# Attention query operands: high and low halves share one tile, with a pool of their own carved from the general unit pool

A Trainium2 kernel in Tile, reviewed for correctness before it was run.

## The reference

~~~python
import math
import jax, jax.numpy as jnp
from jax import lax
import numpy as np
D_MODEL = 1024
BATCH = 1
SEQ = 512
DEPTH = 2
MEM_LEN = 256
EPS = 1e-6
SSM_HEADS = 16
SSM_HEAD_DIM = 64
D_SSM = SSM_HEADS * SSM_HEAD_DIM
SSM_GROUPS = 4
SSM_STATE = 128
SSM_CONV = 4
SSM_CHUNK = 128
CONV_CH = D_SSM + 2 * SSM_GROUPS * SSM_STATE
MLA_HEADS = 16
QK_NOPE = 64
QK_ROPE = 32
V_DIM = 64
Q_LORA = 384
KV_LORA = 256
D_ATTN = MLA_HEADS * V_DIM
ROPE_THETA = 10000.0
Q_BLOCK = 128
D_MIX = D_SSM + D_ATTN
_O1 = D_SSM
_O2 = _O1 + CONV_CH
_O3 = _O2 + SSM_HEADS
_O4 = _O3 + Q_LORA
_O5 = _O4 + KV_LORA
D_IN = _O5 + QK_ROPE
IN_SPLITS = (_O1, _O2, _O3, _O4, _O5)
MEM_HEADS = 4
MEM_HEAD_DIM = D_MODEL // MEM_HEADS
D_FF = 2816
FFN_CONV = 3
kernel_name = "hymba_ssd_mla_memxattn_convffn"
def rmsnorm(x, g):
    xf = x.astype(jnp.float32)
    var = jnp.mean(xf * xf, axis=-1, keepdims=True)
    return (xf * lax.rsqrt(var + EPS) * g.astype(jnp.float32)).astype(x.dtype)
def causal_dwconv(x, w, b):
    k = w.shape[0]
    s = x.shape[1]
    xp = jnp.pad(x, ((0, 0), (k - 1, 0), (0, 0)))
    y = xp[:, 0:s] * w[0]
    for j in range(1, k):
        y = y + xp[:, j:j + s] * w[j]
    return y + b
def rope_tables(positions):
    inv_freq = 1.0 / (ROPE_THETA ** (jnp.arange(0, QK_ROPE, 2, dtype=jnp.float32) / QK_ROPE))
    ang = positions.astype(jnp.float32)[..., None] * inv_freq
    return jnp.cos(ang), jnp.sin(ang)
def apply_rope(t, cos, sin):
    half = t.shape[-1] // 2
    t1, t2 = t[..., :half], t[..., half:]
    out = jnp.concatenate([t1 * cos - t2 * sin, t2 * cos + t1 * sin], axis=-1)
    return out.astype(t.dtype)
def segsum_exp(a):
    t = a.shape[-1]
    cs = jnp.cumsum(a, axis=-1)
    diff = cs[..., :, None] - cs[..., None, :]
    mask = jnp.tril(jnp.ones((t, t), dtype=bool))
    return jnp.exp(jnp.where(mask, diff, -jnp.inf))
def ssd_scan(x, dt, a, bm, cm):
    out_dtype = x.dtype
    x = x.astype(jnp.float32)
    bm = bm.astype(jnp.float32)
    cm = cm.astype(jnp.float32)
    b, l, h, p = x.shape
    g, n = bm.shape[-2:]
    r = h // g
    c = l // SSM_CHUNK
    xd = (x * dt[..., None]).reshape(b, c, SSM_CHUNK, g, r, p)
    ad = jnp.moveaxis((dt * a).reshape(b, c, SSM_CHUNK, g, r), 2, -1)
    a_cs = jnp.cumsum(ad, axis=-1)
    bc = bm.reshape(b, c, SSM_CHUNK, g, n)
    cc = cm.reshape(b, c, SSM_CHUNK, g, n)
    lmat = segsum_exp(ad)
    cb = jnp.einsum('bclgn,bcsgn->bcgls', cc, bc)
    y_diag = jnp.einsum('bcgls,bcgrls,bcsgrp->bclgrp', cb, lmat, xd)
    decay_states = jnp.exp(a_cs[..., -1:] - a_cs)
    states = jnp.einsum('bclgn,bcgrl,bclgrp->bcgrpn', bc, decay_states, xd)
    chunk_decay = jnp.exp(a_cs[..., -1])
    def step(prev, inp):
        st, dec = inp
        return prev * dec[..., None, None] + st, prev
    init = jnp.zeros((b, g, r, p, n), jnp.float32)
    _, prev_states = lax.scan(step, init, (jnp.moveaxis(states, 1, 0), jnp.moveaxis(chunk_decay, 1, 0)))
    prev_states = jnp.moveaxis(prev_states, 0, 1)
    y_off = jnp.einsum('bclgn,bcgrpn,bcgrl->bclgrp', cc, prev_states, jnp.exp(a_cs))
    return (y_diag + y_off).reshape(b, l, h, p).astype(out_dtype)
def mla_attention(c_q, c_kv, k_rope, q_norm, w_uq, kv_norm, w_ukv, cos, sin):
    b, s, _ = c_q.shape
    q = (rmsnorm(c_q, q_norm) @ w_uq).reshape(b, s, MLA_HEADS, QK_NOPE + QK_ROPE)
    q_nope = q[..., :QK_NOPE]
    q_pe = apply_rope(q[..., QK_NOPE:], cos[:, :, None, :], sin[:, :, None, :])
    kv = (rmsnorm(c_kv, kv_norm) @ w_ukv).reshape(b, s, MLA_HEADS, QK_NOPE + V_DIM)
    k_nope, v = kv[..., :QK_NOPE], kv[..., QK_NOPE:]
    k_pe = apply_rope(k_rope, cos, sin)
    scale = (QK_NOPE + QK_ROPE) ** -0.5
    outs = []
    for i in range(s // Q_BLOCK):
        q0 = i * Q_BLOCK
        kend = q0 + Q_BLOCK
        sc = (jnp.einsum('bqhd,bkhd->bhqk', q_nope[:, q0:kend], k_nope[:, :kend])
              + jnp.einsum('bqhr,bkr->bhqk', q_pe[:, q0:kend], k_pe[:, :kend]))
        sc = sc.astype(jnp.float32) * scale
        mask = (q0 + jnp.arange(Q_BLOCK))[:, None] >= jnp.arange(kend)[None, :]
        pr = jax.nn.softmax(jnp.where(mask, sc, -jnp.inf), axis=-1).astype(v.dtype)
        outs.append(jnp.einsum('bhqk,bkhd->bqhd', pr, v[:, :kend]))
    return jnp.concatenate(outs, axis=1).reshape(b, s, D_ATTN)
def memory_attention(h, m, w_q, w_k, w_v, w_o):
    b, s, _ = h.shape
    ml = m.shape[1]
    q = (h @ w_q).reshape(b, s, MEM_HEADS, MEM_HEAD_DIM)
    k = (m @ w_k).reshape(b, ml, MEM_HEADS, MEM_HEAD_DIM)
    v = (m @ w_v).reshape(b, ml, MEM_HEADS, MEM_HEAD_DIM)
    sc = jnp.einsum('bqhd,bkhd->bhqk', q, k).astype(jnp.float32) * (MEM_HEAD_DIM ** -0.5)
    pr = jax.nn.softmax(sc, axis=-1).astype(v.dtype)
    o = jnp.einsum('bhqk,bkhd->bqhd', pr, v).reshape(b, s, D_MODEL)
    return o @ w_o
def conv_glu_ffn(h, w_up, conv_w, conv_b, w_down):
    u = causal_dwconv(h @ w_up, conv_w, conv_b)
    gate, val = u[..., :D_FF], u[..., D_FF:]
    return (jax.nn.silu(gate) * val) @ w_down
def setup_inputs(seed: int = 0) -> dict:
    key = jax.random.key(seed)
    ks = iter(jax.random.split(key, 64))
    def nrm(shape, scale):
        return jax.random.normal(next(ks), shape, jnp.float32) * scale
    def gain(shape):
        return 1.0 + nrm(shape, 0.02)
    L = DEPTH
    dt0 = jnp.exp(jax.random.uniform(next(ks), (L, SSM_HEADS), jnp.float32,
                                     math.log(1e-3), math.log(1e-1)))
    dt_bias = dt0 + jnp.log(-jnp.expm1(-dt0))
    a_log = jnp.log(jax.random.uniform(next(ks), (L, SSM_HEADS), jnp.float32, 1.0, 16.0))
    offsets = jax.random.randint(next(ks), (BATCH, 1), 0, 1024, dtype=jnp.int32)
    positions = offsets + jnp.arange(SEQ, dtype=jnp.int32)[None, :]
    return {
        "x": nrm((BATCH, SEQ, D_MODEL), 1.0),
        "mem": nrm((BATCH, MEM_LEN, D_MODEL), 1.0),
        "positions": positions,
        "norm_mix": gain((L, D_MODEL)),
        "w_in": nrm((L, D_MODEL, D_IN), D_MODEL ** -0.5),
        "ssm_conv_w": nrm((L, SSM_CONV, CONV_CH), SSM_CONV ** -0.5),
        "ssm_conv_b": nrm((L, CONV_CH), 0.02),
        "dt_bias": dt_bias,
        "a_log": a_log,
        "d_skip": 1.0 + nrm((L, SSM_HEADS), 0.1),
        "ssm_norm": gain((L, D_SSM)),
        "q_norm": gain((L, Q_LORA)),
        "w_uq": nrm((L, Q_LORA, MLA_HEADS * (QK_NOPE + QK_ROPE)), Q_LORA ** -0.5),
        "kv_norm": gain((L, KV_LORA)),
        "w_ukv": nrm((L, KV_LORA, MLA_HEADS * (QK_NOPE + V_DIM)), KV_LORA ** -0.5),
        "attn_out_norm": gain((L, D_ATTN)),
        "w_out": nrm((L, D_MIX, D_MODEL), D_MIX ** -0.5),
        "norm_mem_q": gain((L, D_MODEL)),
        "norm_mem_kv": gain((L, D_MODEL)),
        "w_mq": nrm((L, D_MODEL, D_MODEL), D_MODEL ** -0.5),
        "w_mk": nrm((L, D_MODEL, D_MODEL), D_MODEL ** -0.5),
        "w_mv": nrm((L, D_MODEL, D_MODEL), D_MODEL ** -0.5),
        "w_mo": nrm((L, D_MODEL, D_MODEL), D_MODEL ** -0.5),
        "norm_ffn": gain((L, D_MODEL)),
        "w_up": nrm((L, D_MODEL, 2 * D_FF), D_MODEL ** -0.5),
        "ffn_conv_w": nrm((L, FFN_CONV, 2 * D_FF), FFN_CONV ** -0.5),
        "ffn_conv_b": nrm((L, 2 * D_FF), 0.02),
        "w_down": nrm((L, D_FF, D_MODEL), D_FF ** -0.5),
        "final_norm": gain((D_MODEL,)),
    }
def reference(x, mem, positions, norm_mix, w_in, ssm_conv_w, ssm_conv_b, dt_bias, a_log,
              d_skip, ssm_norm, q_norm, w_uq, kv_norm, w_ukv, attn_out_norm, w_out,
              norm_mem_q, norm_mem_kv, w_mq, w_mk, w_mv, w_mo, norm_ffn, w_up,
              ffn_conv_w, ffn_conv_b, w_down, final_norm):
    b, s, _ = x.shape
    cos, sin = rope_tables(positions)
    for i in range(DEPTH):
        h = rmsnorm(x, norm_mix[i])
        proj = h @ w_in[i]
        z, xbc, dt_raw, c_q, c_kv, k_rope = jnp.split(proj, IN_SPLITS, axis=-1)
        xbc = jax.nn.silu(causal_dwconv(xbc, ssm_conv_w[i], ssm_conv_b[i]))
        xs = xbc[..., :D_SSM].reshape(b, s, SSM_HEADS, SSM_HEAD_DIM)
        bm = xbc[..., D_SSM:D_SSM + SSM_GROUPS * SSM_STATE].reshape(b, s, SSM_GROUPS, SSM_STATE)
        cm = xbc[..., D_SSM + SSM_GROUPS * SSM_STATE:].reshape(b, s, SSM_GROUPS, SSM_STATE)
        dt = jax.nn.softplus(dt_raw.astype(jnp.float32) + dt_bias[i].astype(jnp.float32))
        a = -jnp.exp(a_log[i].astype(jnp.float32))
        y = ssd_scan(xs, dt, a, bm, cm) + xs * d_skip[i][:, None]
        y_ssm = rmsnorm(y.reshape(b, s, D_SSM) * jax.nn.silu(z), ssm_norm[i])
        y_att = mla_attention(c_q, c_kv, k_rope, q_norm[i], w_uq[i], kv_norm[i], w_ukv[i], cos, sin)
        y_att = rmsnorm(y_att, attn_out_norm[i])
        x = x + jnp.concatenate([y_ssm, y_att], axis=-1) @ w_out[i]
        x = x + memory_attention(rmsnorm(x, norm_mem_q[i]), rmsnorm(mem, norm_mem_kv[i]),
                                 w_mq[i], w_mk[i], w_mv[i], w_mo[i])
        x = x + conv_glu_ffn(rmsnorm(x, norm_ffn[i]), w_up[i], ffn_conv_w[i], ffn_conv_b[i], w_down[i])
    return rmsnorm(x, final_norm)
_drawn_inputs = setup_inputs
def setup_inputs(seed=0):
    import zlib
    import numpy as np
    out = dict(_drawn_inputs(seed))
    spreads = {}
    factors = {'ssm_norm': 3.894,
     'q_norm': 4.565,
     'kv_norm': 2.734,
     'attn_out_norm': 3.502,
     'norm_mem_q': 8.0,
     'norm_mem_kv': 8.0,
     'norm_ffn': 3.595,
     'ffn_conv_b': 3.494,
     'final_norm': 2.738}
    for name, (base, spread) in spreads.items():
        noise = np.random.default_rng([zlib.crc32(name.encode()), seed]).standard_normal(out[name].shape)
        drawn = base * np.exp(spread * noise) if base else spread * noise
        out[name] = __import__('jax').numpy.asarray(drawn.astype(out[name].dtype))
    for name, factor in factors.items():
        out[name] = (out[name] * factor).astype(out[name].dtype)
    return out
~~~

## The kernel before

This version passed the check below.

Parts that the change does not touch are left out, as marked.

~~~python
import math
from collections import deque
from contextlib import ExitStack
from itertools import chain
import numpy as np
import concourse.bass as bass
import concourse.tile as tile
from concourse import mybir
from concourse._compat import with_exitstack
F32 = mybir.dt.float32
F32R = mybir.dt.float32r
I32 = mybir.dt.int32
AF = mybir.ActivationFunctionType
ALU = mybir.AluOpType
PSUM = bass.MemoryType.PSUM
DRAM = bass.MemoryType.DRAM
P = 128
S = 512
NT = S // P
DM = 1024
KD = DM // P
L = 2
ML = 256
HEADS = 16
NG = 4
QL = 384
KVL = 256
DFF = 2816
NF = DFF // P
EPS = 1e-6
NEG = -1e30
SMALL = {}
def _small_layout():
    off = 0
    for name, n in (
        ("norm_mix", KD), ("norm_mem_q", KD), ("norm_mem_kv", KD), ("norm_ffn", KD),
        ("ssm_norm", KD), ("attn_out_norm", KD), ("q_norm", QL // P), ("kv_norm", KVL // P),
        ("conv_w", 4 * 16), ("conv_b", 16), ("ffn_w", 3 * 2 * NF), ("ffn_b", 2 * NF),
        ("d_skip", KD), ("dt_bias", HEADS), ("a_log", HEADS),
    ):
        SMALL[name] = (off, n)
        off += n
    return off
NSMALL = _small_layout()
NU = 64
UQ = (-1, 0, 1, -1, 2, 3, -1, 4, 5, -1, 6, 7)
@with_exitstack
def trunk(ctx: ExitStack, tc: tile.TileContext, t: dict, out: bass.AP):
    nc = tc.nc
    V, A, G, T = nc.vector, nc.scalar, nc.gpsimd, nc.tensor
    cp = ctx.enter_context(tc.tile_pool(name="const", bufs=1))
    sb = ctx.enter_context(tc.tile_pool(name="sb", bufs=1))
    ps = ctx.enter_context(tc.tile_pool(name="ps", bufs=1, space=PSUM))
    dr = ctx.enter_context(tc.tile_pool(name="dr", bufs=2, space=DRAM))
    ctx.enter_context(tc.manual_schedule(engines={mybir.EngineType.PE}))
    uid = [0]
    def new(tag, shape, bufs, dt=F32, pool=sb):
        uid[0] += 1
        return pool.tile(list(shape), dt, tag=tag, name=f"{tag}_{uid[0]}", bufs=bufs)
    def unit(dt=F32, shape=(P, S)):
        return new("u", shape, NU, dt)
    def bank():
        return new("ps", [P, S], 8, pool=ps)
    ORDER, FIRST, LAST = "SKVAMTQ", "VSKAMTQ", "SMAT"
    MEM_AT = (3, 5, 7, 9, 11, 13, 14, 15)
    UQ_AT = (0, 1, 2, 4, 5, 6, 8, 9, 10, 12)
    specs = []
    pending = deque()
    cursor = [0]
    raws = deque()
    def fetch(cuts=1):
        name, layer, idx, width, eng = specs[cursor[0]]
        cursor[0] += 1
        raw = new("wraw", [P, 1024], 2)
        cols = [slice(i * width // cuts, (i + 1) * width // cuts) for i in range(cuts)]
        raws.append(((name, layer, idx), cols, eng, raw))
        for c in cols:
            nc.sync.dma_start(raw[:, c], t[name][layer, idx][:, c])
            if cuts > 1:
                yield
    def issue(key, cols, eng, raw):
        hi = new("whi", [P, 1024], 3, F32R)
        lo = new("wlo", [P, 1024], 3, F32R)
        for c in cols:
            A.activation(hi[:, c], raw[:, c], AF.Copy)
            eng.tensor_tensor(lo[:, c], raw[:, c], hi[:, c].bitcast(F32), ALU.subtract)
        pending.append((key, hi, lo))
    def weights(name, layer, idx):
        while len(pending) < 2:
            while cursor[0] < len(specs) and len(raws) < 2:
                list(fetch())
            if not raws:
                break
            issue(*raws.popleft())
        key, hi, lo = pending.popleft()
        assert key == (name, layer, idx), (key, name, layer, idx)
        return hi, lo
    def plan(name, layer, idx, width=1024, eng=None):
        specs.append((name, layer, idx, width, eng or G))
    for layer in range(L):
        for i in (0, 1, 2, 3, 5, 4) + tuple(range(6, 6 + 6 * NG)):
            plan("w_in", layer, i, eng=V if layer == 0 and i < 2 else G)
        for nm, i, n in (("w_uv", 0, 1024), ("w_uq", 0, 768), ("w_uk", 0, 1024)):
            plan(nm, layer, i, n)
        for h in range(HEADS):
            for part in (FIRST if h == 0 else ORDER if h + 2 < HEADS else LAST):
                if part == "V" and h == 0:
                    plan("w_uv", layer, 1)
                elif part == "K" and h == 7:
                    plan("w_uk", layer, 1)
                elif part == "M" and h in MEM_AT:
                    plan("w_mk", layer, MEM_AT.index(h))
                elif part == "Q" and h in UQ_AT[::2]:
                    plan("w_uq", layer, UQ_AT.index(h) // 2 + 1, 768)
        for i in range(8):
            plan("w_mv", layer, i, eng=V if i % 2 else G)
        for i in range(16):
            plan("w_out", layer, i)
        for i in range(8):
            plan("w_mq", layer, i)
        for i in range(8):
            plan("w_mo", layer, i)
        for i in range(2 * NF):
            plan("w_up", layer, i)
        for m in range(KD):
            for i in range(3):
                plan("w_down", layer, 3 * m + i, 1024 if i < 2 else 768, eng=V if i == 1 else G)
    def split(hi, lo, src, scale=None, heng=None, leng=None):
        if scale is None:
            if heng is None:
                A.activation(hi, src, AF.Copy)
            else:
                heng.tensor_copy(hi, src)
            (leng or V).tensor_tensor(lo, src, hi.bitcast(F32), ALU.subtract)
        else:
            A.activation(hi, src, AF.Identity, scale=scale)
            V.scalar_tensor_tensor(lo, src, scale, hi.bitcast(F32), ALU.mult, ALU.subtract)
    def mm3(o, lh, ll, rh, rl, start, stop):
        T.matmul(o, lh, rh, start=start, stop=False)
        T.matmul(o, lh, rl, start=False, stop=False)
        T.matmul(o, ll, rh, start=False, stop=stop)
    xall = cp.tile([P, KD, S], F32, name="xall")
    xT = [xall[:, k] for k in range(KD)]
    small = cp.tile([P, L, NSMALL], F32, name="small")
    nc.sync.dma_start(small[:, 0], t["small"][:, 0])
    first = fetch(4)
    for k in range(KD):
        nc.sync.dma_start(xT[k], t["x"][k])
        if k % 2 == 0:
            next(first, None)
    list(fetch())
    rc = cp.tile([P, 3], F32, name="rc")
    posi = unit(I32)
    fin = cp.tile([P, KD], F32, name="fin")
    def par(layer, name, i, n=1):
        o, _ = SMALL[name]
        return small[:, layer, o + i:o + i + n]
    ones = cp.tile([P, P], F32, name="ones")
    G.memset(ones, 1.0)
    A.activation(new("tiny", [P, NT], 8)[:, 0:1], ones[:, 0:1], AF.Copy)
    ident = cp.tile([P, P], F32, name="ident")
    G.memset(ident, 0.0)
    G.affine_select(out=ident, in_=ident, compare_op=ALU.not_equal, fill=1.0, base=0,
                    pattern=[[-1, P]], channel_multiplier=1)
    triu = cp.tile([P, P], F32, name="triu")
    G.affine_select(out=triu, in_=ones, compare_op=ALU.is_ge, fill=0.0, base=0,
                    pattern=[[1, P]], channel_multiplier=-1)
    mask = cp.tile([P, S], F32, name="mask")
    G.memset(mask, 0.0)
    G.affine_select(out=mask[:, S - P:], in_=mask[:, S - P:], compare_op=ALU.is_ge, fill=NEG,
                    base=0, pattern=[[-1, P]], channel_multiplier=1)
    mhalf = cp.tile([P, NT], F32, name="mhalf")
    G.memset(mhalf, -0.5)
    quart = cp.tile([P, 1], F32, name="quart")
    G.memset(quart, math.pi / 2)
    half = cp.tile([P, L, 5 * 16 + KD], F32, name="half")
    o_cw = SMALL["conv_w"][0]
    o_sn = SMALL["ssm_norm"][0]
    o_al = SMALL["a_log"][0]
    nega = cp.tile([P, L, HEADS], F32, name="nega")
    vf = cp.tile([P, HEADS // 2, 3, 64], F32, name="vf")
    G.memset(vf[:, :, 1], 0.0)
    csc = cp.tile([P, S], F32, name="csc")
    css = cp.tile([P, S], F32, name="css")
    def load_rest():
        nc.sync.dma_start(rc, t["ropec"])
        nc.sync.dma_start(posi, t["positions"].partition_broadcast(P))
        for layer in range(1, L):
            nc.sync.dma_start(small[:, layer], t["small"][:, layer])
        nc.sync.dma_start(fin, t["final_norm"])
    def prepare():
        A.activation(nega, small[:, :, o_al:o_al + HEADS], AF.Exp)
        V.tensor_scalar(nega, nega, -1.0, None, ALU.mult)
        V.tensor_scalar(half[:, :, 0:80], small[:, :, o_cw:o_cw + 80], 0.5, None, ALU.mult)
        V.tensor_scalar(half[:, :, 80:], small[:, :, o_sn:o_sn + KD], 0.5, None, ALU.mult)
# ... lines 196 to 211 left out
    def rstd_cols(acc, n, pre=None, nt=NT):
        pt = bank()
        for c in range(nt):
            T.transpose(pt[:, c * P:(c + 1) * P], acc[:, c * P:(c + 1) * P], ident)
        v = new("tiny", [P, NT], 8)[:, :nt]
        V.tensor_reduce(v, pt.rearrange("p (c k) -> p c k", k=P)[:, :nt], mybir.AxisListType.X, ALU.add)
        if pre is not None:
            V.tensor_tensor(v, v, pre, ALU.mult)
            V.tensor_tensor(v, v, pre, ALU.mult)
        V.tensor_scalar(v, v, 1.0 / n, EPS, ALU.mult, ALU.add)
        r = new("rstd", [P, NT], 8)[:, :nt]
        G.tensor_tensor(r, v, mhalf[:, :nt], ALU.pow)
        if pre is not None:
# ... lines 225 to 235 left out
    class Squares:
        def __init__(self, n=S):
            self.acc, self.n = None, n
        def add(self, src, scale=1.0, eng=None):
            if self.acc is None:
                self.acc = unit()[:, :self.n]
                A.activation(self.acc, src, AF.Square, scale=scale)
            else:
                sq = unit()[:, :self.n]
                A.activation(sq, src, AF.Square, scale=scale)
                (eng or G).tensor_tensor(self.acc, self.acc, sq, ALU.add)
    class Hidden:
# ... lines 248 to 250 left out
        def add(self, k, squares=True, acc=None):
            self.h[k], self.l[k] = unit(F32R), unit(F32R)
            src = xT[k]
            if acc is not None:
                V.tensor_tensor(acc, acc, xT[k], ALU.add)
                src = acc
            split(self.h[k], self.l[k], src, par(self.layer, self.name, k))
            if acc is not None:
                A.copy(xT[k], acc)
            if squares:
                self.s.add(src)
    def proj(hid, wname, layer, idx):
        wh, wl = weights(wname, layer, idx)
# ... lines 264 to 271 left out
    rm = cp.tile([P, ML // P], F32, name="rm")
    rmb = cp.tile([P, ML], F32, name="rmb")
# ... lines 274 to 285 left out
    def mem_parts(layer, k2):
# ... lines 287 to 289 left out
        for k in range(2):
            split(h_[:, k], l_[:, k], mem["t"][k2][:, k], par(layer, "norm_mem_kv", 2 * k2 + k))
            mem["h"].append(h_[:, k])
            mem["l"].append(l_[:, k])
    for layer in range(L):
        cqr, cqh, cql, cqs = [], [], [], Squares()
        ckr, ckh, ckl, cks = [], [], [], Squares()
        N64 = NT * HEADS
        u, e, den, w = (new(f"dt{i}", [P, N64], 1) for i in range(4))
        dt = new("dt", [P, N64], 1)
        acs = new("acs", [P, N64], 1)
        nacs = new("nacs", [P, N64], 1)
        dtd = new("dtd", [P, N64], 1)
        cd = new("cd", [P, N64], 1)
        acsT = new("acsT", [N64, P], 1)
        scr = new("scr", [N64, P], 2, pool=dr)
        kpe = unit()
        def latent_q(i):
# ... lines 308 to 354 left out
        def front():
# ... lines 356 to 373 left out
            for i in range(3):
                V.scalar_tensor_tensor(cqr[i], cqr[i], par(layer, "q_norm", i), pq, ALU.mult, ALU.mult)
                h_, l_ = unit(F32R), unit(F32R)
                split(h_, l_, cqr[i])
                cqh.append(h_)
                cql.append(l_)
            yield
            pk = bcast(rk)
            for i in range(2):
                n_ = unit()
                V.scalar_tensor_tensor(n_, ckr[i], par(layer, "kv_norm", i), pk, ALU.mult, ALU.mult)
                h_, l_ = unit(F32R), unit(F32R)
                split(h_, l_, n_)
                ckh.append(h_)
                ckl.append(l_)
# ... lines 389 to 427 left out
        def ssd(g):
            R = [unit() for _ in range(4)]
            for h in range(4):
                A.dma_start(R[h], scr[16 * g + 4 * h:16 * g + 4 * h + 4].rearrange("a b -> (a b)").partition_broadcast(P))
            yield
            xs, bt, ct = results[g][0:2], results[g][2], results[g][3]
            ag, nag = acs[:, 16 * g:16 * g + 16], nacs[:, 16 * g:16 * g + 16]
            px = [bank(), bank()]
            for cc in range(2):
                for c in range(2):
                    for p_ in range(2):
                        o = (2 * c + p_) * P
                        T.transpose(px[cc][:, o:o + P], xs[p_][:, (2 * cc + c) * P:(2 * cc + c + 1) * P], ident)
            pc = bank()
            for c in range(NT):
                cl = slice(c * P, (c + 1) * P)
                T.matmul(pc[:, cl], bt[:, cl], ct[:, cl], start=True, stop=True)
            pbt = bank()
            for c in range(3):
                T.transpose(pbt[:, c * P:(c + 1) * P], bt[:, c * P:(c + 1) * P], ident)
            xd = []
            dtg = dt[:, 16 * g:16 * g + 16].rearrange("p (h c) -> p c h", c=NT)
            for cc in range(2):
                x_ = unit(shape=(P, 2, 4, 64))
                V.tensor_tensor(x_, px[cc].rearrange("p (c h d) -> p c h d", c=2, h=4),
                                dtg[:, 2 * cc:2 * cc + 2].unsqueeze(3).broadcast_to([P, 2, 4, 64]), ALU.mult)
                xd += [x_[:, 0], x_[:, 1]]
            btk = unit()
            A.copy(btk[:, :3 * P], pbt[:, :3 * P])
            xw = unit(shape=(P, 2, 4, 64))
            xdd = [xw[:, 0], xw[:, 1], unit(shape=(P, 4, 64))]
            dcg = dtd[:, 16 * g:16 * g + 16].rearrange("p (h c) -> p c h", c=NT)
            for c in range(3):
                V.tensor_tensor(xdd[c], px[c // 2][:, (c % 2) * 256:(c % 2) * 256 + 256].rearrange("p (h d) -> p h d", h=4),
                                dcg[:, c].unsqueeze(2).broadcast_to([P, 4, 64]), ALU.mult)
            E = []
            for p_ in range(2):
                e_ = unit()
                for j in range(2):
                    rw = slice(64 * j, 64 * j + 64)
                    A.activation(e_[rw], R[2 * p_ + j][rw], AF.Exp)
                E.append(e_)
            for h in range(4):
                D = R[h]
                G.affine_select(out=D, in_=D, compare_op=ALU.is_ge, fill=NEG, base=0,
                                pattern=[[0, NT], [1, P]], channel_multiplier=-1)
                for c in range(NT):
                    cl = slice(c * P, (c + 1) * P)
                    A.activation(D[:, cl], D[:, cl], AF.Exp, bias=nag[:, 4 * h + c:4 * h + c + 1])
                V.tensor_tensor(D, D, pc, ALU.mult)
            yield
            sw = unit(shape=(P, 2, 256))
            st = [sw[:, 0], sw[:, 1], unit(shape=(P, 256))]
            cdg = cd[:, 16 * g:16 * g + 16].rearrange("p (h c) -> p c h", c=NT)
            pst = [bank(), bank()]
            po = [pst[c // 2][:, (c % 2) * 256:(c % 2) * 256 + 256] for c in range(3)]
            for c in range(3):
                T.matmul(po[c], btk[:, c * P:(c + 1) * P], xdd[c].rearrange("p h d -> p (h d)"), start=True, stop=True)
            A.copy(st[0], po[0])
            for c in (1, 2):
                t_ = unit()[:, :256]
                V.tensor_tensor(t_.rearrange("p (h d) -> p h d", h=4), po[c - 1].rearrange("p (h d) -> p h d", h=4),
                                cdg[:, c].unsqueeze(2).broadcast_to([P, 4, 64]), ALU.mult)
                if c == 1:
                    V.tensor_tensor(po[c], po[c], t_, ALU.add)
                    A.copy(st[c], po[c])
                else:
                    V.tensor_tensor(st[c], po[c], t_, ALU.add)
            yield
            yield
            yds = [bank(), bank()]
            for p_ in range(2):
                for c in range(NT):
                    cl = slice(c * P, (c + 1) * P)
                    for j in range(2):
                        h = 2 * p_ + j
                        T.matmul(yds[p_][64 * j:64 * j + 64, cl], xd[c][:, h], R[h][:, cl], start=True, stop=True)
            for p_ in range(2):
                yd = yds[p_]
                yo = bank()
                for c in range(1, NT):
                    cl = slice(c * P, (c + 1) * P)
                    T.matmul(yo[:, cl], st[c - 1][:, p_ * P:(p_ + 1) * P], ct[:, cl], start=True, stop=True)
                V.tensor_tensor(E[p_][:, P:], yo[:, P:], E[p_][:, P:], ALU.mult)
                V.scalar_tensor_tensor(yd, xs[p_], par(layer, "d_skip", 2 * g + p_), yd, ALU.mult, ALU.add)
                V.tensor_tensor(yd[:, P:], yd[:, P:], E[p_][:, P:], ALU.add)
                y = unit()
                V.tensor_tensor(y, yd, results[g][4 + p_], ALU.mult)
                yss.add(y, 0.5)
                ys.append(y)
                yield
        att, atts = [None] * KD, Squares()
        sc = 1.0 / math.sqrt(96.0)
        NSET = 1
        kk = []
        def key_tiles():
            for s_ in range(NSET):
                d = {}
                for nm, r0 in (("a", 64), ("b", 0)):
                    kh_, kl_ = d[nm] = (unit(F32R), unit(F32R))
                    rr = slice(r0, r0 + 64)
                    A.copy(kh_[rr], kpe[rr])
                    V.tensor_tensor(kl_[rr], kpe[rr], kh_[rr].bitcast(F32), ALU.subtract)
                kk.append(d)
        vp = {}
        def values(hf):
            vh, vl = weights("w_uv", layer, hf)
            for c in range(NT):
                acc = bank()
                for k in range(2):
                    mm3(acc, ckh[k][:, c * P:(c + 1) * P], ckl[k][:, c * P:(c + 1) * P],
                        vh[:, k * S:(k + 1) * S], vl[:, k * S:(k + 1) * S], k == 0, k == 1)
                if c == NT - 1:
                    A.copy(vf[:, 4 * hf:4 * hf + 4, 0:3:2], acc.rearrange("p (h a d) -> p h a d", a=2, d=64))
                    yield
                    break
                a3 = acc.rearrange("p (h d) -> p h d", d=64)
                for b in range(2):
                    v_ = unit(F32R, (P, 4, 2, 64))
                    A.activation(v_[:, :, 0], a3[:, 4 * b:4 * b + 4], AF.Copy)
                    V.tensor_tensor(v_[:, :, 1], a3[:, 4 * b:4 * b + 4], v_[:, :, 0].bitcast(F32), ALU.subtract)
                    for h in range(4):
                        vp[c, 8 * hf + 4 * b + h] = v_[:, h].rearrange("p a d -> p (a d)")
                if c == 1:
                    yield
        uk = {}
        def keys(pr):
            if pr % 4 == 0:
                uk[0] = weights("w_uk", layer, pr // 4)
            ukh, ukl = uk[0]
            acc = bank()
            for k in range(2):
                o = (2 * (pr % 4) + k) * P
                mm3(acc, ukh[:, o:o + P], ukl[:, o:o + P], ckh[k], ckl[k], k == 0, k == 1)
            for nm, rows in (("a", slice(0, 64)), ("b", slice(64, 128))):
                kh_, kl_ = kk[pr % NSET][nm]
                A.activation(kh_[rows], acc[rows], AF.Copy)
                V.tensor_tensor(kl_[rows], acc[rows], kh_[rows].bitcast(F32), ALU.subtract)
        uq = {}
        qq = {}
        qpe = {}
        def query_tile(i):
            if i % 2 == 0:
                uq[0] = weights("w_uq", layer, i // 2)
            uqh, uql = uq[0]
            acc = bank()
            for k in range(3):
                o = (3 * (i % 2) + k) * P
                mm3(acc, uqh[:, o:o + P], uql[:, o:o + P], cqh[k], cql[k], k == 0, k == 2)
            return acc
        def query_rope(i):
            acc, sn = query_tile(i), bank()
            V.tensor_tensor(sn, acc, css, ALU.mult)
            V.tensor_tensor(acc, acc, csc, ALU.mult)
            ph, pl = new("qph", (P, 2, S), 1, F32R), new("qpl", (P, 2, S), 1, F32R)
            for j, src in enumerate((acc, sn)):
                split(ph[:, j], pl[:, j], src)
            qpe[0] = ph, pl
        def query_pair(i, pr):
            acc = query_tile(i)
            for j in range(2):
                qh, ql = unit(F32R), unit(F32R)
                rows, r0, s0 = slice(64 * j, 64 * j + 64), 64 - 64 * j, 32 * ((2 * pr + j) % 4)
                A.activation(qh[rows], acc[rows], AF.Copy)
                V.tensor_tensor(ql[rows], acc[rows], qh[rows].bitcast(F32), ALU.subtract)
                for dst, src in zip((qh, ql), qpe[0]):
                    for c in range(2):
                        nc.sync.dma_start(dst[r0 + 32 * c:r0 + 32 * c + 32].bitcast(F32),
                                          src[s0:s0 + 32, c].bitcast(F32))
                qq[2 * pr + j] = qh, ql
        def queries(h):
            if h in UQ_AT:
                i = UQ_AT.index(h) + 2
                if UQ[i] < 0:
                    query_rope(i)
                else:
                    query_pair(i, UQ[i])
        pp = {}
        def scores(h):
            qh, ql = qq.pop(h)
            kh_, kl_ = kk[(h // 2) % NSET]["ab"[h % 2]]
            rs = new("rs", [P, NT], 4)
            b01 = bank()
            banks = {3: bank(), 2: bank(), 1: b01[:, :2 * P], 0: b01[:, 2 * P:]}
            pr_ = {}
            for i in (3, 2, 1, 0):
                n = (i + 1) * P
                q_ = slice(i * P, n)
                s_ = banks[i]
                n = max(n, 2 * P)
                mm3(s_[:, :n], qh[:, q_], ql[:, q_], kh_[:, :n], kl_[:, :n], True, True)
            for i in (3, 2, 1, 0):
                n = (i + 1) * P
                s_ = banks[i]
                nm_ = new("nm", [P, 1], 8)
                V.tensor_tensor_reduce(s_[:, :n], s_[:, :n], mask[:, S - n:], -sc, 3e38,
                                       ALU.add, ALU.min, nm_)
                p_ = unit()
                A.activation(p_[:, :n], s_[:, :n], AF.Exp, bias=nm_, scale=-1.0, accum_out=rs[:, i:i + 1])
                V.reciprocal(rs[:, i:i + 1], rs[:, i:i + 1])
                G.tensor_scalar(p_[:, :n], p_[:, :n], rs[:, i:i + 1], 1.0, ALU.mult, ALU.mult)
                pr_[i] = p_
            pp[h] = pr_
        pt_ = {}
        def transposes(h):
            pr_ = pp.pop(h)
            pts = [bank(), bank(), bank()]
            ptj = [pts[0], pts[1][:, 0:384], pts[2][:, 0:256], pts[1][:, 384:512]]
            for jj in (0, 1, 3, 2):
                for i in range(jj, NT):
                    T.transpose(ptj[jj][:, (i - jj) * P:(i - jj + 1) * P], pr_[i][:, jj * P:(jj + 1) * P], ident)
            hl = []
            for b, n in ((0, S), (1, 3 * P)):
                h_, l_ = unit(F32R), unit(F32R)
                split(h_[:, :n], l_[:, :n], pts[b][:, :n])
                hl.append((h_, l_))
            f_ = new("f", [P, P], 3)
            A.copy(f_, pts[1][:, 3 * P:])
            b_ = unit(F32R)
            split(b_[:, :256], b_[:, 256:], pts[2][:, :256])
            hl.append((b_[:, :256], b_[:, 256:]))
            pt_[h] = hl, f_
        def attend(h):
            hl, f_ = pt_.pop(h)
            o_ = bank()
            for jj in range(3):
                n = S - jj * P
                for part in range(2):
                    T.matmul(o_[:, jj * P:], vp[jj, h], hl[jj][part][:, :n],
                             start=jj == 0 and part == 0, stop=jj == 2 and part == 1)
                if jj == 1:
                    T.matmul(o_[:, 3 * P:], vf[:, h // 2, h % 2:h % 2 + 2].rearrange("p a d -> p (a d)"), f_,
                             start=False, stop=False)
            if h % 2 == 0:
                att[h // 2] = unit()
            ao, j = att[h // 2], h % 2
            ol = unit()
            A.copy(ol[0:64], o_[64:128])
            V.tensor_tensor(ao[64 * j:64 * j + 64], o_[0:64], ol[0:64], ALU.add)
            if j:
                atts.add(ao)
        yh, yl = [None] * 16, [None] * 16
        rows = {}
        def mixed(i):
            src = ys[i] if i < 8 else att[i - 8]
            g_ = half[:, layer, 80 + i:81 + i] if i < 8 else par(layer, "attn_out_norm", i - 8)
            yh[i], yl[i] = unit(F32R), unit(F32R)
            split(yh[i], yl[i], src, g_)
        mkh, mkl = [], []
        def mem_key(m):
            wh, wl = weights("w_mk", layer, m)
            acc = bank()[:, :ML]
            for k in range(KD):
                c = slice(k * P, (k + 1) * P)
                mm3(acc, wh[:, c], wl[:, c], mem["h"][k], mem["l"][k], k == 0, k == KD - 1)
            j = m % 2
            if j == 0:
                mkh.append(unit(F32R, (P, 2, ML)))
                mkl.append(unit(F32R, (P, 2, ML)))
            V.tensor_tensor(acc, acc, rmb, ALU.mult)
            split(mkh[-1][:, j], mkl[-1][:, j], acc)
        def attention_head():
            yield from values(0)
            query_rope(0)
            yield
            keys(0)
            query_pair(1, 0)
            yield
        def attention():
            late = values(1)
            for h in range(HEADS):
                for part in (FIRST if h == 0 else ORDER if h + 2 < HEADS else LAST):
                    if part == "S":
                        scores(h)
                    elif part == "K" and h % 2 and h + 1 < HEADS:
                        keys((h + 1) // 2)
                    elif part == "V" and h < 2:
                        next(late)
                    elif part == "A" and h > 1:
                        attend(h - 2)
                    elif part == "T" and h:
                        transposes(h - 1)
                    elif part == "M" and h in MEM_AT:
                        mem_key(MEM_AT.index(h))
                    elif part == "Q":
                        queries(h)
                if h < 2:
                    for k2 in (2 * h, 2 * h + 1):
                        mem_parts(layer, k2)
                if h == 3:
                    rows["r"] = rstd_cols(yss.acc, DM)
                if h == 5:
                    rows["s"] = bcast_sb(rows["r"])
                if h > 4 and h % 2:
                    mixed(8 + (h - 5) // 2)
                if h + 2 >= HEADS:
                    mixed(h + 2 - HEADS)
                yield
        def memory():
            mem_load()
            if layer == 0:
                yield
                for k2 in range(4):
                    mem_squares(k2)
                    yield
                V.tensor_copy(rm, rstd_cols(mem["q"].acc, DM, nt=2))
                yield
                A.copy(rmb, bcast(rm, 2)[:, :ML])
        def projections():
            for g in range(NG):
                yield from inproj(g)
                if g == 0:
                    key_tiles()
            yield from attention_head()
        START = (5, 10, 16, 21)
        scans = [ssd(g) for g in range(NG)]
        lead, side = front(), memory()
        next(lead)
        for pos, _ in enumerate(chain(projections(), attention())):
# ... lines 747 to 752 left out
        hid = Hidden(layer, "norm_mem_q")
        def out_proj(m, q_):
            acc = bank()
            wh, wl = weights("w_out", layer, 2 * m + q_)
            for k in range(KD):
                c = slice(k * P, (k + 1) * P)
                mm3(acc, wh[:, c], wl[:, c], yh[8 * q_ + k], yl[8 * q_ + k], k == 0, k == KD - 1)
            return acc
        def mix(m, acc, r, last):
# ... lines 762 to 767 left out
        def mem_value(i):
# ... lines 769 to 777 left out
            if kp == 3:
                for c in range(2):
                    mvh[c, hf], mvl[c, hf] = unit(F32R), unit(F32R)
                    split(mvh[c, hf], mvl[c, hf], mva[c], rm[:, c:c + 1])
        for i in range(8):
            mem_value(i)
# ... lines 784 to 799 left out
        def mem_queries(hd):
            r_ = []
            for d in range(2):
                acc = proj(hid, "w_mq", layer, 2 * hd + d)
                h_, l_ = unit(F32R), unit(F32R)
                split(h_, l_, acc)
                r_.append((h_, l_))
            mq[hd] = r_
        def mem_scores(hd):
            q = mq.pop(hd)
            rs = new("rs", [P, NT], 4)
            banks = [bank(), bank()]
            pr_ = []
            for i in range(NT):
                q_ = slice(i * P, (i + 1) * P)
                s_ = banks[i // 2][:, (i % 2) * ML:(i % 2) * ML + ML]
                for d in range(2):
                    mm3(s_, q[d][0][:, q_], q[d][1][:, q_], mkh[hd][:, d], mkl[hd][:, d], d == 0, d == 1)
            for i in range(NT):
                s_ = banks[i // 2][:, (i % 2) * ML:(i % 2) * ML + ML]
                mx = new("mx", [P, 1], 8)
                V.tensor_reduce(mx, s_, mybir.AxisListType.X, ALU.max)
                nm_ = new("nm", [P, 1], 8)
                V.tensor_tensor(nm_, mx, nrsc[:, i:i + 1], ALU.mult)
                p_ = unit()
# ... lines 825 to 829 left out
        def mem_transposes(hd):
            pr_ = mp.pop(hd)
            r_ = []
            for c in range(2):
# ... lines 834 to 836 left out
                h_, l_ = unit(F32R), unit(F32R)
                split(h_, l_, pt)
                r_.append((h_, l_))
            mpt[hd] = r_
        def mem_attend(hd):
            r_ = mpt.pop(hd)
            for d in range(2):
# ... lines 844 to 848 left out
                h_, l_ = unit(F32R), unit(F32R)
                split(h_, l_, acc)
                oh.append(h_)
                ol_.append(l_)
# ... lines 853 to 866 left out
        rx = rstd_cols(hid.s.acc, DM)
        rsc = new("rstd", [P, NT], 8)
        V.tensor_scalar(rsc, rx, 1.0 / 16, None, ALU.mult)
        nrsc = new("rstd", [P, NT], 8)
        V.tensor_scalar(nrsc, rsc, -1.0, None, ALU.mult)
        mem_queries(1)
# ... lines 873 to 894 left out
        for j in range(NF):
            cv = []
            for q_ in range(2):
                ch = j + NF * q_
                cv.append((ch, proj(hid, "w_up", layer, 2 * j + q_)))
                if j == 0 and q_ == 0:
                    rx = rstd_cols(hid.s.acc, DM)
            if j == 0:
                rxb = bcast_sb(rx)
            for q_ in range(2):
                ch, acc = cv[q_]
                y = unit()
                V.tensor_tensor(acc, acc, rxb, ALU.mult)
# ... lines 908 to 910 left out
                for d in (1, 2):
                    V.scalar_tensor_tensor(y[:, d:], acc[:, :S - d], fw(2 - d), y[:, d:], ALU.mult, ALU.add)
                cv[q_] = acc, y
            (gb, gy), (_, vy) = cv
            A.activation(gb, gy, AF.Silu)
            V.tensor_tensor(gb, gb, vy, ALU.mult)
            fh, fl = unit(F32R), unit(F32R)
            split(fh, fl, gb)
            gh.append(fh)
            gl.append(fl)
        last = layer == L - 1
        fs = Squares()
        if not last:
            hid = Hidden(layer + 1, "norm_mix")
        def down(acc, wh, wl, q_, cols=slice(0, S), between=None):
            for k in range(8 if q_ < 2 else 6):
                c = slice(k * P, (k + 1) * P)
                i = 8 * q_ + k
                if between and i in between:
                    finish(*between[i])
                mm3(acc, wh[:, c], wl[:, c], gh[i][:, cols], gl[i][:, cols], i == 0, i == NF - 1)
        for m in range(KD - 1 if last else KD):
            acc = bank()
            for q_ in range(3):
                down(acc, *weights("w_down", layer, 3 * m + q_), q_)
            if last:
                V.tensor_tensor(xT[m], xT[m], acc, ALU.add)
# ... lines 938 to 940 left out
    m, half_s = KD - 1, S // 2
    wts = [weights("w_down", L - 1, 3 * m + q_) for q_ in range(3)]
    state = {}
    def finish(hf, step):
# ... lines 945 to 952 left out
        else:
            pf = bcast(state["r"], NT // 2)
            for k in range(KD):
                V.scalar_tensor_tensor(xT[k][:, cols], xT[k][:, cols], fin[:, k:k + 1], pf[:, :half_s],
                                       ALU.mult, ALU.mult)
                if k % 2:
                    nc.sync.dma_start(out[k - 1:k + 1].rearrange("k p s -> p k s")[:, :, cols], xall[:, k - 1:k + 1, cols])
    for hf in range(2):
        acc = bank()
        for q_ in range(3):
            down(acc[:, :half_s], *wts[q_], q_, slice(hf * half_s, (hf + 1) * half_s),
                 {6: (0, 1), 12: (0, 2)} if hf else None)
        state["acc"] = acc
# ... lines 966 to 1043 left out
def kernel(**inputs):
# ... lines 1045 to 1049 left out
    for name, a in arrays.items():
        feed[f"in_{name}"] = a
        args[name] = nc.dram_tensor(f"in_{name}", a.shape, mybir.dt.from_np(a.dtype), kind="ExternalInput").ap()
    out = nc.dram_tensor("out_0", (KD, P, S), F32, kind="ExternalOutput").ap()
# ... lines 1054 to 1059 left out
~~~

## The change

The change cuts the number of small SBUF-to-SBUF transfers that copy the rotary part of the queries. The high and low parts of the rotary result now sit side by side in one `qp` tile, and each head's query has both parts in one `q` tile. One transfer per 32-row piece then moves both halves, so a head needs two transfers where it needed four. The `q` tag gets four buffers of 4 KiB, and `NU` falls from 64 to 56 so that the SBUF footprint stays the same.

~~~diff
--- before.py
+++ after.py
@@ -41,9 +41,9 @@
         SMALL[name] = (off, n)
         off += n
     return off
 NSMALL = _small_layout()
-NU = 64
+NU = 56
 UQ = (-1, 0, 1, -1, 2, 3, -1, 4, 5, -1, 6, 7)
 @with_exitstack
 def trunk(ctx: ExitStack, tc: tile.TileContext, t: dict, out: bass.AP):
     nc = tc.nc
@@ -578,23 +578,23 @@
         def query_rope(i):
             acc, sn = query_tile(i), bank()
             V.tensor_tensor(sn, acc, css, ALU.mult)
             V.tensor_tensor(acc, acc, csc, ALU.mult)
-            ph, pl = new("qph", (P, 2, S), 1, F32R), new("qpl", (P, 2, S), 1, F32R)
+            qp = new("qp", (P, 2, 2, S), 1, F32R)
             for j, src in enumerate((acc, sn)):
-                split(ph[:, j], pl[:, j], src)
-            qpe[0] = ph, pl
+                split(qp[:, j, 0], qp[:, j, 1], src)
+            qpe[0] = qp
         def query_pair(i, pr):
             acc = query_tile(i)
             for j in range(2):
-                qh, ql = unit(F32R), unit(F32R)
+                q_ = new("q", (P, 2, S), 4, F32R)
+                qh, ql = q_[:, 0], q_[:, 1]
                 rows, r0, s0 = slice(64 * j, 64 * j + 64), 64 - 64 * j, 32 * ((2 * pr + j) % 4)
                 A.activation(qh[rows], acc[rows], AF.Copy)
                 V.tensor_tensor(ql[rows], acc[rows], qh[rows].bitcast(F32), ALU.subtract)
-                for dst, src in zip((qh, ql), qpe[0]):
-                    for c in range(2):
-                        nc.sync.dma_start(dst[r0 + 32 * c:r0 + 32 * c + 32].bitcast(F32),
-                                          src[s0:s0 + 32, c].bitcast(F32))
+                for c in range(2):
+                    nc.sync.dma_start(q_[r0 + 32 * c:r0 + 32 * c + 32].bitcast(F32),
+                                      qpe[0][s0:s0 + 32, c].bitcast(F32))
                 qq[2 * pr + j] = qh, ql
         def queries(h):
             if h in UQ_AT:
                 i = UQ_AT.index(h) + 2
~~~

## The check

The check is the build for the chip, then a run in the instruction-level simulator with its race detector on. The run must end, and the outputs must be finite and agree with the reference within bounds. The ways it can end:

A. it passes
B. a data race: two accesses to the same memory (SBUF, PSUM or DRAM) that nothing orders, a PSUM bank conflict among them
C. a semaphore race: a wait that different increments can meet, or an increment or clear that is not ordered with a wait and can change what the wait sees
D. deadlock or hang: instructions wait on each other for ever, whether the build finds the cycle, the simulator stops, or the run times out
E. NaN or inf turns up in an output or on the way
F. wrong values: finite, but they differ from the reference by more than the check allows
G. a read of memory that was never written or still holds another tile's data, or an access out of bounds
H. the build refuses the kernel: no space, an operand or instruction that the hardware rules do not allow, or a check of the builder such as low-precision accumulation
I. the chip stops the program with an error

## The review, before the run

**Layout, safe.** `qp` is `(P, 2, 2, S)`, indexed by piece and then by high/low. `qpe[0][s0:s0 + 32, c]` is `[32, 2, S]`, the shape of `q_[r0 + 32 * c:...]`. High lands in `q_[:, 0]` and low in `q_[:, 1]`, as before. The activation and subtract fill rows `64j..64j+63`, and the two transfers fill the other 64, so no row is read unwritten. The `F32R`/`F32` bitcasts keep the element size.

**Ordering, safe.** All accesses go through tracked tiles, with no hand-written semaphores. `qp` keeps one buffer, and each `query_rope` comes after the pairs that read the previous one.

**`q` slots, safe.** At most four queries are live (heads 0 to 3 after `queries(0)`). `scores(h)` releases one before each later pair.

**SBUF space, safe.** 64 × 2 KiB equals 56 × 2 KiB plus 4 × 4 KiB, and `qp` equals `qph` plus `qpl`. The visible tags sum to about 207.5 KiB, just under the roughly 208 KiB the Trainium skill's SBUF page calls usable. The left-out `mem_parts` tiles (8 units) and the `bcast_sb` result can therefore only come from tag `u`.

**PSUM and numerics, unchanged.** Banks, matmul order and values stay the same.

**`u` slots, least trusted.** The eight reserved units are not always freed by the move. At head 7 only q8 and q9 are live, which cost four units before. First writes of one tag go in code order, and PE is held to code order by `manual_schedule`. PE can run ahead only until it needs a tile that has no slot.

Live `u` tiles in `attention()` at h = 7, when `transposes(6)` writes its outputs:

- `kk` 4, `ckh`/`ckl` 4 (needed by `keys` until h = 13), `cqh`/`cql` 6 (needed until h = 12).
- `vp` 9: only the group for heads 0 to 3 is finished.
- `ys` 8: `mixed(0)` comes at h = 14.
- `mem["h"]`/`mem["l"]` 8.
- `mkh`/`mkl` 4: `mem_key(2)` opened the second pair just before, since M precedes T in `ORDER`.
- `att[1]` and `att[2]` 2, `yh[8]`/`yl[8]` 2, `atts.acc` 1, `rows["s"]` 1.
- probabilities of head 7: 4.

That is 53. The four probabilities of head 6 are already counted as released by PE's transposes. `transposes(6)` then needs five units: two pairs, plus `b_`. The total is 58 against 56, so the fourth request finds no slot.

What could release one? PE can go on to `scores(8)`, but then comes `attend(6)`, which needs all five tiles. `transposes(7)`, which would free head 7's probabilities, stands behind `attend(6)` in PE order. `mixed(9)`, which would free `att[1]`, needs two units that come later in tag order. Nothing else on the list has its last reader ahead of that point. This is a closed cycle.

With 64 slots the same point holds 58 plus four for q8 and q9, or 62, and fits. The margin is worse at h = 8 (60) and h = 11 (61), while h = 4 and h = 6 come to exactly 56. A count too high by one or two would not rescue the kernel.

**Other phases at 56.** The FFN needs 16 hidden units, 1 broadcast and 42 gate tiles, or 59. The last `proj` calls can run ahead into free banks and release the hidden tiles, so that phase survives. `out_proj` and `down` also pass 56 but escape the same way. The scan of group 2 beside `inproj(3)` is near the limit, and left-out lines decide it.

The block lies in the slot plan, so the builder should find it before any value is computed.

Chances: A 8%, B 1%, C 1%, D 85%, E 0.5%, F 1%, G 1%, H 2%, I 0.5%.

Forecast: D

## The result

The version deadlocked.

~~~text
DeadlockException: Deadlock detected!
Tile whi_697_3304 (needed by I-3306, InstActivation from kernel.py::85) is waiting for a slot of tag 'whi' of pool 'sb' (bufs=3); all of that tag's slots are held by whi_578_2865, whi_634_3069, whi_675_3213.
Tile wraw_738_3462 (needed by I-3463, InstDMACopy from kernel.py::78) is waiting for a slot of tag 'wraw' of pool 'sb' (bufs=2); all of that tag's slots are held by wraw_674_3211, wraw_696_3302.
Tile u_669_3199 (needed by I-3201, InstTensorTensor from kernel.py::134) is waiting for a slot of tag 'u' of pool 'sb' (bufs=56); all of that tag's slots are held by u_106_595, u_107_596, u_108_600, u_109_601, u_110_605, u_111_606, u_119_655, u_120_656, u_122_661, u_123_662, u_145_795, u_146_796, u_147_799, u_148_800, u_189_1067, u_197_1113, u_251_1405, u_261_1462, u_318_1789, u_326_1840, u_364_2022, u_367_2035, u_370_2048, u_375_2084, u_384_2120, u_397_2175, u_398_2178, u_400_2188, u_401_2191, u_420_2260, u_421_2261, u_422_2266, u_423_2267, u_438_2330, u_439_2333, u_453_2388, u_454_2389, u_45 [cut]
If the tiles on a line above must be live at the same time, raise bufs= for their tag or give some of them another tag.
  line 1054, in kernel: with tile.TileContext(nc) as tc:
~~~

## The repair

A later version passed the same check. Against the failing version:

~~~diff
--- before.py
+++ after.py
@@ -36,19 +36,19 @@
         ("norm_mix", KD), ("norm_mem_q", KD), ("norm_mem_kv", KD), ("norm_ffn", KD),
         ("ssm_norm", KD), ("attn_out_norm", KD), ("q_norm", QL // P), ("kv_norm", KVL // P),
         ("conv_w", 4 * 16), ("conv_b", 16), ("ffn_w", 3 * 2 * NF), ("ffn_b", 2 * NF),
         ("d_skip", KD), ("dt_bias", HEADS), ("a_log", HEADS),
     ):
         SMALL[name] = (off, n)
         off += n
     return off
 NSMALL = _small_layout()
-NU = 56
+NU = 68
 UQ = (-1, 0, 1, -1, 2, 3, -1, 4, 5, -1, 6, 7)
 @with_exitstack
 def trunk(ctx: ExitStack, tc: tile.TileContext, t: dict, out: bass.AP):
     nc = tc.nc
     V, A, G, T = nc.vector, nc.scalar, nc.gpsimd, nc.tensor
     cp = ctx.enter_context(tc.tile_pool(name="const", bufs=1))
     sb = ctx.enter_context(tc.tile_pool(name="sb", bufs=1))
     ps = ctx.enter_context(tc.tile_pool(name="ps", bufs=1, space=PSUM))
     dr = ctx.enter_context(tc.tile_pool(name="dr", bufs=2, space=DRAM))
@@ -573,33 +573,34 @@
             acc = bank()
             for k in range(3):
                 o = (3 * (i % 2) + k) * P
                 mm3(acc, uqh[:, o:o + P], uql[:, o:o + P], cqh[k], cql[k], k == 0, k == 2)
             return acc
         def query_rope(i):
             acc, sn = query_tile(i), bank()
             V.tensor_tensor(sn, acc, css, ALU.mult)
             V.tensor_tensor(acc, acc, csc, ALU.mult)
-            qp = new("qp", (P, 2, 2, S), 1, F32R)
-            for j, src in enumerate((acc, sn)):
-                split(qp[:, j, 0], qp[:, j, 1], src)
-            qpe[0] = qp
+            qpe[0] = []
+            for src in (acc, sn):
+                h_, l_ = unit(F32R), unit(F32R)
+                split(h_, l_, src)
+                qpe[0].append((h_, l_))
         def query_pair(i, pr):
             acc = query_tile(i)
             for j in range(2):
-                q_ = new("q", (P, 2, S), 4, F32R)
-                qh, ql = q_[:, 0], q_[:, 1]
+                qh, ql = unit(F32R), unit(F32R)
                 rows, r0, s0 = slice(64 * j, 64 * j + 64), 64 - 64 * j, 32 * ((2 * pr + j) % 4)
                 A.activation(qh[rows], acc[rows], AF.Copy)
                 V.tensor_tensor(ql[rows], acc[rows], qh[rows].bitcast(F32), ALU.subtract)
                 for c in range(2):
-                    nc.sync.dma_start(q_[r0 + 32 * c:r0 + 32 * c + 32].bitcast(F32),
-                                      qpe[0][s0:s0 + 32, c].bitcast(F32))
+                    for dst, src in zip((qh, ql), qpe[0][c]):
+                        nc.sync.dma_start(dst[r0 + 32 * c:r0 + 32 * c + 32].bitcast(F32),
+                                          src[s0:s0 + 32].bitcast(F32))
                 qq[2 * pr + j] = qh, ql
         def queries(h):
             if h in UQ_AT:
                 i = UQ_AT.index(h) + 2
                 if UQ[i] < 0:
                     query_rope(i)
                 else:
                     query_pair(i, UQ[i])
         pp = {}
~~~

## Which parts matter

Each of these was run through the same check:

- only the part of the repair at lines 45 to 45 (from `NU = 56`) of the failing version: was refused by the build ("ValueError: Not enough space for pool "sb" with 197.375 kb per partition, max_allocated=0 in MemoryType.SB. There was 173.625 kb per partition left /   Pool allocated at kernel.py:52 /   line 1055, in kernel: trunk(tc, args, out)")
- only the part of the repair at lines 595 to 596 (from `nc.sync.dma_start(q_[r0 + 32 * c:r0 + 32 * c + 32].bitcast(F32),`) of the failing version: was refused by the build ("IndexError: slice (Some(0), Some(32), None) for dimension 0 is out of range [0, 2] for [2, 512] /   line 747, in trunk: for pos, _ in enumerate(chain(projections(), attention())): /   line 742, in projections: yield from attention_head()")
- the repair without its part at lines 45 to 45 (from `NU = 56`) of the failing version: deadlocked, as before
- the repair without its part at lines 582 to 585 (from `qp = new("qp", (P, 2, 2, S), 1, F32R)`) of the failing version: was refused by the build ("IndexError: slice (Some(0), Some(32), None) for dimension 0 is out of range [0, 2] for [2, 512] /   line 746, in trunk: for pos, _ in enumerate(chain(projections(), attention())): /   line 741, in projections: yield from attention_head()")
- the repair without its part at lines 589 to 590 (from `q_ = new("q", (P, 2, S), 4, F32R)`) of the failing version: was refused by the build ("ValueError: Not enough space for pool "sb" with 189.375 kb per partition, max_allocated=0 in MemoryType.SB. There was 173.625 kb per partition left /   Pool allocated at kernel.py:52 /   line 1057, in kernel: trunk(tc, args, out)")

## Why

**Where it stops.** Line 134 is the subtract in `split`, so `u_669` is a low half. After it come tiles 670 to 673 and then `wraw_674`. That is the rest of `transposes` (`h_`, `l_`, `f_`, `b_`) followed directly by a `weights` call, so the waiter is the first `l_` of a `transposes`, and `Q` fetches weights next.

The trip can be counted from tile numbers:

- From `wraw_674` to `wraw_696` is 22: the weight tiles 3, the query pair 3, `scores` 12, `keys` 1, `attend` 3.
- The raw tile before `whi_634` is 633, and 633 to 674 is 41: `mem_key(2)` 6, `transposes(6)` 9, `mixed(9)` 2, `scores(8)` 12, `attend(6)` 3, `transposes(7)` 9.

The second sum fits h = 8 only; h = 10 gives 42. The waiter belongs to `transposes(7)`.

**The arithmetic.** Ahead of it in code order, the live `u` tiles are:

- `kk` 4, `ckh`/`ckl` 4, `cqh`/`cql` 6, `vp` 9, `ys` 8
- memory halves 8, `mkh`/`mkl` 4
- `att[2]` and `att[3]` 2, `yh`/`yl` 4
- the running squares 1, `rows["s"]` 1
- the probabilities of head 8: 4

That is 55. The first `h_` takes slot 56, and `l_` finds none. `h_` cannot leave, because the subtract that needs `l_` reads it.

**The cycle.** PE follows code order: `transposes(7)`, the query tile, `scores(9)`, `keys(5)`, `attend(7)`. `attend(7)` reads `l_`, so PE stops there. The holders' last readers are `attend(7)` itself (values of heads 4 to 7) or come later: `transposes(8)` for head 8's probabilities, and `mixed(10)` for `att[2]`, whose outputs also follow in tag order.

The `whi` and `wraw` lines are consequences. `whi_634` is the query weight, which h = 9 reads again after `attend(7)`. `whi_675` is for the `mem_key` of h = 9, also after it.

**Why the change does it.** `NU = 56` removes eight units for good, and `new("q", (P, 2, S), 4, F32R)` reserves them for queries. At this point only the query of head 9 is live, worth two units. Before, the same place needed 55 + 2 + 2 = 59 of 64. Equal bytes did not mean equal capacity.

**The repair.** Two parts act together: `NU = 68` and the return of `qh, ql` to `unit(F32R)`.

- Without `NU = 68`, the repair deadlocks as before.
- `NU = 68` alone needs 197.375 kb where 173.625 is left. The repair without its `q` part needs 189.375.

The whole repair, with the rotary tiles in units too, uses the failing version's bytes again: 68 × 2 KiB equals 56 × 2 + 16 + 8. This cures the shortage; it does not hide it.

Moving the rotary result into units accounts for 68 in place of 64. The earlier version passed with 64 and separate rotary tiles, so that move is not what removes the deadlock. The transfer loop only follows the tile shapes and gives back the saving of two transfers per head. The `IndexError` runs show that these edits depend on each other, nothing more.

**Not settled.** The holder list is cut after 37 full names. Those fit the inventory, but the rest is inferred. Whether `whi_578` is the second `w_uk` block rests on `bcast_sb` making two tiles, and its lines are left out. By the same count h = 11 would need 58, so one more slot would probably not do (not run). What follows this stop was not tested with 56.

## On a chip

The build stops with `DeadlockException`, so no program from this version reaches a chip. The objection is not mere strictness: by the tool message and the code, with PE in code order and `u` tiles first written in code order no slot can come free, so there is no schedule to run.

## The review in hindsight

The letter and the cause were right. The deciding step was listing the live `u` tiles with their last readers and asking who could release one. Its figure of 60 for h = 8 (55 plus five) agrees with the tool's 56 slots and the second tile waiting.

The place was wrong. "`attend(6)`, which needs all five tiles" was not checked against the matmul order. `attend` takes the pairs one `jj` at a time, so the first pair's slots come back after two matmuls. Only two free slots are needed at once, one `h_` and its `l_`. At h = 7 that is 53 + 2 = 55, which fits. At h = 8 it is 57, which does not.

"A count too high by one or two would not rescue the kernel" was therefore too confident: by the corrected count the shortage is one slot at h = 8 and two at h = 11, so a count too high by two could have meant a kernel that fits.

"At most four queries are live (heads 0 to 3 after `queries(0)`)" holds as a bound, but its example is off. `FIRST` puts `S` before `Q`, so head 0's query is already popped in code order and three remain. The verdict on the `q` slots stands: no `q` tile waits in the tool message.

## What to carry to other kernels

When buffers move from a shared tag to one of their own, equal bytes are not enough. Recount the shared tag at every point where the new tag's slots stand partly empty. For each request that finds no slot, list every holder's last reader and see whether it comes later in the fixed PE order or itself waits for a slot of that tag. Count how many new tiles must coexist from the order in which the consumer reads them, since a consumer that takes operands one pair at a time can return slots early.
